# A change to a kernel

A Trainium2 kernel in raw Bass. Each change is traced through the code before it is run; then its result is given, and at the end why.

## The inputs

From the reference program:

~~~python
D_MODEL = 1024
BATCH = 1
SEQ = 1024
DEPTH = 2
GRID_W = 64
Q_BLOCK = 128
HEAD_DIM = 64
EPS = 1e-6
ROPE_THETA = 10000.0
A_HEADS = 8
A_KV_HEADS = 2
A_GROUPS = A_HEADS // A_KV_HEADS
A_Q = A_HEADS * HEAD_DIM
A_KV = A_KV_HEADS * HEAD_DIM
A_OUT = A_Q
B_HEADS = 8
B_NOPE = 64
B_ROPE = 32
B_V = 64
B_Q_LORA = 256
B_KV_LORA = 128
B_OUT = B_HEADS * B_V
C_HEADS = 16
C_KV_HEADS = 4
C_GROUPS = C_HEADS // C_KV_HEADS
C_Q = C_HEADS * HEAD_DIM
C_KV = C_KV_HEADS * HEAD_DIM
WINDOW = 128
EVEN_IN = A_Q + 2 * A_KV + A_OUT + B_Q_LORA + B_KV_LORA + B_ROPE + B_OUT
EVEN_MIX = A_OUT + B_OUT
ODD_IN = C_Q + 2 * C_KV + C_Q
ODD_MIX = C_Q
N_EVEN = (DEPTH + 1) // 2
N_ODD = DEPTH // 2
DEPTH_2 = 1
CHUNK = 64
D_MIX = D_MODEL
D_LRU = D_MIX // 2
LRU_BLOCKS = 8
LRU_BLOCK = D_LRU // LRU_BLOCKS
CONV_WIDTH = 4
LRU_C = 8.0
GLA_HEADS = 4
GLA_DV = (D_MIX - D_LRU) // GLA_HEADS
GLA_DK = GLA_DV // 2
GLA_K = GLA_HEADS * GLA_DK
GLA_V = GLA_HEADS * GLA_DV
GATE_RANK = 16
GATE_TAU = 16.0
def setup_inputs(seed=0):
    out = dict(first_inputs(seed))
    for name, value in second_inputs(seed + 1).items():
        if name != "x":
            out[name + "_2"] = value
    return out
def setup_inputs(seed=0):
    import zlib
    import numpy as np
    out = dict(_drawn_inputs(seed))
    spreads = {}
    factors = {'norm_w': 8.0,
     'a_q_norm': 8.0,
     'a_k_norm': 8.0,
     'b_q_lora_norm': 8.0,
     'b_kv_lora_norm': 8.0,
     'c_sink': 8.0,
     'norm1_2': 2.899,
     'lru_ba_2': 36.326,
     'lru_bi_2': 32.542,
     'gla_b_alpha_2': 8.0,
     'gla_norm_2': 6.818,
     'norm2_2': 4.29,
     'final_norm_2': 7.767,
     'conv_b_2': 3.217}
    for name, (base, spread) in spreads.items():
        noise = np.random.default_rng([zlib.crc32(name.encode()), seed]).standard_normal(out[name].shape)
        drawn = base * np.exp(spread * noise) if base else spread * noise
        out[name] = __import__('jax').numpy.asarray(drawn.astype(out[name].dtype))
    for name, factor in factors.items():
        out[name] = (out[name] * factor).astype(out[name].dtype)
    return out
~~~

## The kernel

This version passes the check below. Parts that the changes do not touch are left out, as marked.

~~~python
from contextlib import ExitStack
import numpy as np
import concourse.bass as bass
from concourse import mybir
F32 = mybir.dt.float32
F32R = mybir.dt.float32r
ALU = mybir.AluOpType
ACT = mybir.ActivationFunctionType
AX_X = mybir.AxisListType.X
P = 128
SEQ = 1024
DM = 1024
TT = SEQ // P
DT = DM // P
HALF = 512
HD = 64
EPS = 1e-6
GRID_W = 64
# ... lines 19 to 33 left out
def shape_constants():
# ... lines 35 to 43 left out
    row, col = tok // GRID_W, tok % GRID_W
# ... lines 45 to 47 left out
    at = angles(tok, B_ROPE)
# ... lines 49 to 56 left out
    at, where = 0, {}
# ... lines 58 to 64 left out
    def up(self, *key, by=1):
        self.n += by
        self.values[key] = self.n
        return self.sem, by
    def landed(self, *key):
        return self.up(*key, by=16)
    def at(self, *key):
        return self.sem, (1 if self.known is None else self.known[key])
# ... lines 73 to 79 left out
    def up(self, *key):
        return self.chain.up(self.name, *key)
    def at(self, *key):
        return self.chain.at(self.name, *key)
def rows(i, n=P):
    return slice(i * n, (i + 1) * n)
def halves(h):
    return slice(h * HALF, (h + 1) * HALF)
def build(nc, d, where, known):
    pe, act, dve, pool, sp = nc.tensor, nc.scalar, nc.vector, nc.gpsimd, nc.sync
# ... lines 90 to 100 left out
    ps = ctx.enter_context(nc.psum_tensor("ps", [P, 8, HALF], F32))
    def pair(b, r=slice(0, P)):
        return ps[r, b:b + 2, :].rearrange("p b n -> p (b n)")
# ... lines 104 to 106 left out
    GS = place("GS", 1.0, [P, 2, DT])
    ONEC = place("ONEC", 1.0625, [P, 1])
    CS = place("CS", 1.09375, [P, DT])
    MS, SR, RC, RC2 = (place(n, 1.125 + 0.03125 * i, [P, TT]) for i, n in enumerate(("MS", "SR", "RC", "RC2")))
# ... lines 111 to 118 left out
    IDENT = place("IDENT", 2.0625, [P, P])
# ... lines 120 to 124 left out
    SQX = place("SQX", 35, [P, 3, SEQ])
# ... lines 126 to 135 left out
    FIRST = Stage(X, SQX, HH, HL)
    LAST = Stage(place("XF", 143.5, [P, DT, SEQ]), place("SQF", 67.25, [P, 3, SEQ]), None, None)
# ... lines 138 to 186 left out
        both = WH[:, s, 0:w.kt, 0:w.out]
# ... lines 188 to 216 left out
    def act_evict(t, dst, func=ACT.Copy, scale=1.0):
        act.wait_ge(*w_used.at(t))
        act.activation(dst, pair(2 * (t % 2), slice(0, tiles[t].out)), func, scale=scale).then_inc(*ev_act.up(t))
# ... lines 220 to 257 left out
    sq_made, sq_summed = signal("sq_made"), signal("sq_summed")
    tok_summed, ms_made, sr_made, rc_made = signal("tok_summed"), signal("ms_made"), signal("sr_made"), signal("rc_made")
    spread_made, spread_turned = signal("spread_made"), signal("spread_turned")
    def act_square(n, f, buffer=None, gain=1.0, made=sq_made, summed=sq_summed, at=FIRST):
        buffer = buffer or at.sq
        if f >= 2:
            act.wait_ge(*summed.at(n, f - 2))
        act.activation(buffer[:, f % 2, :], at.x[:, f, :], ACT.Square, scale=gain).then_inc(*made.up(n, f))
    def act_last_square(n, h, buffer=None, gain=1.0, made=sq_made, summed=sq_summed, at=FIRST):
        buffer, f = buffer or at.sq, DT - 1
        act.wait_ge(*summed.at(n, f - 2))
        act.activation(buffer[:, f % 2, halves(h)], at.x[:, f, halves(h)], ACT.Square, scale=gain).then_inc(*made.up(n, f, h))
    def dve_add_last_square(n, h, buffer=SQX, made=sq_made, summed=sq_summed):
# ... lines 271 to 273 left out
        dve.tensor_tensor(buffer[:, 2, halves(h)], buffer[:, 2, halves(h)], buffer[:, f % 2, halves(h)], ALU.add).then_inc(
            *summed.up(n, f, h))
    def dve_no_squares(n, buffer=SQX, summed=sq_summed):
        dve.memset(buffer[:, 2, :], 0.0).then_inc(*summed.up(n, -1))
    def dve_add_square(n, f, buffer=SQX, made=sq_made, summed=sq_summed):
        dve.wait_ge(*made.at(n, f))
        dve.wait_ge(*summed.at(n, f - 1))
        dve.tensor_tensor(buffer[:, 2, :], buffer[:, 2, :], buffer[:, f % 2, :], ALU.add).then_inc(*summed.up(n, f))
    def pe_stay_awake(n, bank):
        for _ in range(n):
            pe.matmul(ps[:, bank, 0:P], IDENT[:, :], IDENT[:, :], start=True, stop=True)
    def pe_token_sums(n, bank, buffer=SQX, summed=sq_summed, by_halves=True):
        if not by_halves:
            pe.wait_ge(*summed.at(n, DT - 1))
        for t in range(TT):
            if by_halves and t % 4 == 0:
                pe.wait_ge(*summed.at(n, DT - 1, t // 4))
            last = pe.matmul(ps[:, bank, t:t + 1], buffer[:, 2, rows(t)], ONEC[:, 0:1], start=True, stop=True)
        last.then_inc(*tok_summed.up(n))
    def act_root(n):
        act.wait_ge(*ms_made.at(n))
        act.activation(SR[:, :], MS[:, :], ACT.Sqrt).then_inc(*sr_made.up(n))
    def dve_inverse_root(n, sums, out):
        dve.tensor_scalar(MS[:, :], sums, 1.0 / DM, EPS, ALU.mult, ALU.add).then_inc(*ms_made.up(n))
        dve.wait_ge(*sr_made.at(n))
        dve.reciprocal(out[:, :], SR[:, :]).then_inc(*rc_made.up(n))
    def dve_spread(n, rc, at=FIRST, spot=None):
        spot = at.sq[:, 0, :] if spot is None else spot
        dve.wait_ge(*rc_made.at(n))
# ... lines 303 to 305 left out
    def pe_spread(n, at=FIRST, spot=None, bank=6):
# ... lines 307 to 345 left out
    def dve_last_residual(t, gate=None, at=FIRST):
        f = DT - 1
        dve.wait_ge(*w_used.at(t))
        for h in range(2):
            dve.scalar_tensor_tensor(at.x[:, f, halves(h)], ps[:, 2 * (t % 2) + h, :], gate[:, f:f + 1] if gate is not None else 1.0,
                                     at.x[:, f, halves(h)], ALU.mult, ALU.add).then_inc(*(ev_dve.up(t) if h else ev_dve.up(t, 0)))
# ... lines 352 to 382 left out
    col, packs = {}, []
# ... lines 384 to 393 left out
        col[name] = COLB[:, r0 + j:r0 + j + 1]
# ... lines 395 to 405 left out
    def sp_mod_rows(n):
# ... lines 407 to 409 left out
        sp.dma_start(MKW[:, n % 2, :], d["ada_w"][layer, rows(k), part * DM:(part + 1) * DM]).then_inc(*mk_loaded[n % 2].landed(n))
# ... lines 411 to 428 left out
    def dve_mod_part(m):
# ... lines 430 to 432 left out
        dve.tensor_tensor(MOD[:, c], ps[:, 6, 0:DT], col["ada_b"][:, c], ALU.add).then_inc(*mod_made.up("part", m))
# ... lines 434 to 436 left out
    def dve_mod_gain(layer):
        dve.scalar_tensor_tensor(GS[:, layer, :], MOD[:, 24 * layer + 8:24 * layer + 16], 1.0,
                                 col["norm_w"][:, 8 * layer:8 * layer + 8], ALU.add, ALU.mult).then_inc(
            *mod_made.up(layer, "gain"))
        dve.wait_ge(*mod_made.at(layer, "gain"))
    def sp_start():
        sp.dma_start(IDENT[:, :], const("ident")).then_inc(*ident_in.landed())
# ... lines 444 to 449 left out
        for k in range(DT):
            if k >= 4:
                sp.wait_ge(*awk_used.at(k - 4))
            sp.dma_start(AWK[:, k % 4, :], d["ada_w"][0, rows(k), 0:2 * DM]).then_inc(*awk_loaded[k % 4].landed(k))
    def pe_start():
# ... lines 455 to 457 left out
        pe.transpose(ps[:, 4, P:2 * P], PACKB[:, :], IDENT[:, :]).then_inc(*packs_turned.up())
# ... lines 459 to 477 left out
    def act_start():
        for t in range(TT):
# ... lines 480 to 482 left out
            act.activation(SQX[:, t % 2, :], XIN[:, t, :], ACT.Square, accum_out=S1[:, t:t + 1]).then_inc(*sums_made.up(t))
            if t == 2:
                act.wait_ge(*cols_copied.at())
                act.activation(CS[:, :], col["c"], ACT.Silu).then_inc(*cs_made.up())
# ... lines 487 to 506 left out
    def dve_start():
# ... lines 508 to 517 left out
        dve.tensor_scalar(MS[:, :], S1[:, :], 1.0 / DM, EPS, ALU.mult, ALU.add).then_inc(*ms_made.up(0))
        dve_row_block(2)
        dve.wait_ge(*sr_made.at(0))
        dve.reciprocal(RC[:, :], SR[:, :]).then_inc(*rc_made.up(0))
# ... lines 522 to 531 left out
        dve.tensor_tensor(MOD[:, 0:16], ps[:, 4, 0:16], col["ada_b"][:, 0:16], ALU.add).then_inc(*mod_made.up(0, "sum", "first"))
        dve.wait_ge(*mod_made.at(0, "sum", "first"))
# ... lines 534 to 549 left out
    def act_modulate():
        act.wait_ge(*mod_made.at(0, "gain"))
        for f in range(DT):
            if f % 2 == 0:
# ... lines 554 to 556 left out
                act.activation(T1[:, 0, :], XN[:, f, :], ACT.Identity, bias=MOD[:, f:f + 1],
                               scale=GS[:, 0, f:f + 1]).then_inc(*act_scaled.up(f))
# ... lines 559 to 624 left out
    def act_rope_copy(t, r, gain, rows_=slice(0, P), square=True, G=None):
        g = (G if G is not None else RG0)[rows_, (r + 1) % 2, :]
        act.wait_ge(*w_used.at(t))
        if not square:
            act.activation(g, pair(2 * (t % 2), rows_), ACT.Copy, scale=gain).then_inc(*ev_act.up(t))
            return
        act.activation(g, pair(2 * (t % 2), rows_), ACT.Copy, scale=gain).then_inc(*rope_copied.up(r))
        act.activation(RSQ[rows_, r % 2, :], pair(2 * (t % 2), rows_), ACT.Square).then_inc(*ev_act.up(t))
# ... lines 633 to 641 left out
    def dve_rope_norm(r):
        ms, sr, rc = (SMR[:, j, :] for j in range(3))
        dve.tensor_scalar(ms, ps[:, 4, 0:2 * TT], 1.0 / HD, EPS, ALU.mult, ALU.add).then_inc(*rope_ms.up(r))
        dve.wait_ge(*rope_sr.at(r))
        dve.reciprocal(rc, sr).then_inc(*rope_rc.up(r))
# ... lines 647 to 649 left out
    def act_rope_root(r):
        act.wait_ge(*rope_ms.at(r))
        act.activation(SMR[:, 1, :], SMR[:, 0, :], ACT.Sqrt).then_inc(*rope_sr.up(r))
# ... lines 653 to 713 left out
    def act_latent(c):
# ... lines 715 to 717 left out
        act.activation(SQ2[:, c, :], pair(2 * (t % 2)), ACT.Square).then_inc(*ev_act.up(t))
    def act_latent_roots():
        for n in range(2):
            act.wait_ge(*lat_ms.at(n))
            act.activation(SML[:, n, 1, :], SML[:, n, 0, :], ACT.Sqrt).then_inc(*lat_sr.up(n))
# ... lines 723 to 726 left out
    def act_even_proj():
# ... lines 728 to 730 left out
        for j, t in enumerate(EVEN_PROJ):
# ... lines 732 to 762 left out
            elif j == 4:
                act.wait_ge(*w_used.at(t))
                act.activation(RWD[0:B_ROPE, :], pair(2 * (t % 2), slice(B_ROPE, 2 * B_ROPE)), ACT.Copy).then_inc(
# ... lines 766 to 785 left out
    def dve_latent_sums():
# ... lines 787 to 789 left out
        dve.tensor_tensor(S1[:, :], ps[:, 4, 0:TT], S1[:, :], ALU.add).then_inc(*lat_ms.up("both"))
        dve.wait_ge(*lat_ms.at("both"))
        dve.tensor_scalar(SML[:, 0, 0, :], S1[:, :], 1.0 / B_QL, EPS, ALU.mult, ALU.add).then_inc(*lat_ms.up(0))
        dve.wait_ge(*lat_summed.at(2))
        dve.tensor_scalar(SML[:, 1, 0, :], ps[:, 6, 0:TT], 1.0 / B_KVL, EPS, ALU.mult, ALU.add).then_inc(*lat_ms.up(1))
        for n in range(2):
            dve.wait_ge(*lat_sr.at(n))
            dve.reciprocal(SML[:, n, 2, :], SML[:, n, 1, :]).then_inc(*lat_rc.up(n))
# ... lines 798 to 811 left out
    def dve_even_proj():
        dve_modulate()
        dve.tensor_scalar(QKG[:, 0:4], col["a_q_norm"].to_broadcast([P, 4]), HD ** -0.5, None, ALU.mult)
        dve.tensor_copy(QKG[:, 4:5], col["a_k_norm"]).then_inc(*qk_gains.up())
# ... lines 816 to 1006 left out
    def dve_dense(D):
        g = D.tag
        for s in range(N + 6):
# ... lines 1010 to 1022 left out
            if 3 <= s < N + 2 and s % 2 == 1:
# ... lines 1024 to 1028 left out
                dve.reciprocal(RI[:, c], RS[:, c]).then_inc(*ri_done.up(g, pg))
# ... lines 1030 to 1245 left out
    def dve_t_inverse(D, u):
        g = D.tag
        dve.wait_ge(*t_sums.at(g, u))
        dve.reciprocal(D.INV[:, :], ps[:, t_sums_bank(u), :]).then_inc(*t_inverse.up(g, u))
    def add_t_part(eng, D, u, k):
        g = D.tag
        eng.wait_ge(*t_exp.at(g, u, k, 1))
        if k == 1:
# ... lines 1254 to 1257 left out
            first = D.PT[:, 0, :, :]
        else:
# ... lines 1260 to 1262 left out
            first = D.SUM[u % 2][:, :, :]
        eng.tensor_tensor(D.SUM[u % 2][:, :, :], first, D.PT[:, k, :, :], ALU.add).then_inc(
# ... lines 1265 to 1535 left out
    def dve_even_out():
# ... lines 1537 to 1546 left out
        dve.wait_ge(*tok_summed.at(1))
# ... lines 1548 to 1649 left out
        bank = q % 8
# ... lines 1651 to 1665 left out
    def pe_odd_proj():
# ... lines 1667 to 1669 left out
        for q in range(len(O_STEPS)):
            pe_odd_product(q)
            if q < 2:
                pe.wait_ge(*ev_act.at(ODD_KV[2 + q]))
                for t in range(TT):
                    last = pe.transpose(pair(4 + 2 * q)[:, rows(t)], VFC[:, q, rows(t)], IDENT[:, :])
                last.then_inc(*vc_turned.up(q))
    def act_odd_high(o):
        for i in range(2):
# ... lines 1679 to 1685 left out
            c = slice(2 * i, 2 * i + 2)
# ... lines 1687 to 1701 left out
    def act_odd_copies(q):
        j, o = O_STEPS[q]
        act.wait_ge(*od_used.at(q))
        for g, n, sign in O_SHARES[o]:
            if od_sharers(j, g, n)[0] == o:
# ... lines 1707 to 1712 left out
                act.activation(od_out(j, g, n), ps[:, q % 8, :], ACT.Copy, scale=float(sign)).then_inc(*od_copied.up(j, o, g, n))
# ... lines 1714 to 1718 left out
    def act_odd_proj():
# ... lines 1720 to 1724 left out
        act.activation(SP8[:, 0, :], col["lambda"], ACT.Abs).then_inc(*soft.up("abs"))
        act.wait_ge(*soft.at("abs"))
        act.activation(SP8[:, 1, :], SP8[:, 0, :], ACT.Exp, scale=-1.0).then_inc(*soft.up("exp"))
        for i in range(2):
            act_evict(ODD_KV[i], KC[:, i, :], scale=HD ** -0.5)
# ... lines 1730 to 1783 left out
    def dve_odd_sum(o):
        for i in range(2):
            c, e = slice(2 * i, 2 * i + 2), slice(DT // 2 + 2 * i, DT // 2 + 2 * i + 2)
# ... lines 1787 to 1804 left out
    def dve_odd_low(o):
        for i in range(2):
            c = slice(2 * i, 2 * i + 2)
# ... lines 1808 to 1810 left out
    def dve_odd_adds(q):
        j, o = O_STEPS[q]
        for g, n, sign in O_SHARES[o]:
            sharers = od_sharers(j, g, n)
            i = sharers.index(o)
# ... lines 1816 to 1823 left out
    def dve_softplus():
        lam, terms = col["lambda"], 9
# ... lines 1826 to 1828 left out
        dve.reciprocal(SP8[:, 3, :], SP8[:, 2, :]).then_inc(*soft.up("over"))
# ... lines 1830 to 1877 left out
    C_RS, C_RI, C_NM = (place(n, 117.5 + 0.03125 * i, [P, 2, 4]) for i, n in enumerate(("C_RS", "C_RI", "C_NM")))
# ... lines 1879 to 1899 left out
    def pe_c_scores(g):
        i, n = g // TT, g % TT
        lo, hi, _ = window(n)
        w, keys = (hi - lo) * P, slice(lo * P, hi * P)
# ... lines 1904 to 1917 left out
    def pe_c_turn(g):
# ... lines 1919 to 1921 left out
        for k in range(nk):
# ... lines 1923 to 1926 left out
            for e in range(2):
                for p in range(2):
                    last = pe.transpose(ps[:, 4 + k, rows(2 * e + p)], C_PR[g % 2][:, 2 * p + e, rows(3 - nk + k)], IDENT[:, :])
            last.then_inc(*c_turned.up(g, k))
    def pe_c_spread(g):
# ... lines 1932 to 1934 left out
        for p in range(2):
            last = pe.transpose(ps[:, 7, rows(2 + p)], C_RID[g % 2][:, rows(p)], IDENT[:, :])
# ... lines 1937 to 1947 left out
        last = len(O_STEPS)
# ... lines 1949 to 1981 left out
    def dve_c_inverse(g):
# ... lines 1983 to 1985 left out
        dve.reciprocal(C_RI[:, g % 2, :], C_RS[:, g % 2, :]).then_inc(*c_inverse.up(g))
# ... lines 1987 to 2020 left out
    def act_c_raise(g, p, e):
# ... lines 2022 to 2027 left out
        act.activation(C_PR[g % 2][:, hd, c0:WIN + 1], C_SB[:, hd, c0:WIN + 1], ACT.Exp, bias=C_NM[:, g % 2, hd:hd + 1],
                       scale=-1.0, accum_out=C_RS[:, g % 2, hd:hd + 1]).then_inc(*c_raised.up(g, p, e))
# ... lines 2030 to 2098 left out
    def act_raw_high(f):
# ... lines 2100 to 2103 left out
        act.activation(HH[:, f, :], X[:, f, :], ACT.Copy, scale=GAINS[:, f:f + 1]).then_inc(*raw_high.up(f))
# ... lines 2105 to 2108 left out
    def pe_odd_out():
        pe_stay_awake(7, 0)
        pe.wait_ge(*c_mixed.at(NG - 1))
        pe_stay_awake(9, 2 * (ODD_OUT[0] % 2))
# ... lines 2113 to 2115 left out
    def act_odd_out():
        act.wait_ge(*c_mixed.at(NG - 1))
        act_split_mix(1, mix_of)
        def gained(f, h=None):
            gain = col["final_norm"][:, f:f + 1]
            if h is None:
                act_square("gained", f, SQG, gain, sg_made, sg_summed)
            else:
                act_last_square("gained", h, SQG, gain, sg_made, sg_summed)
        for f, t in enumerate(ODD_OUT[:-1]):
            act_high(t + 1)
            act.wait_ge(*ev_dve.at(t))
            act_square(2, f)
# ... lines 2129 to 2140 left out
        act_root("gained")
        act_root(2)
# ... lines 2143 to 2147 left out
    def dve_odd_out():
        dve.wait_ge(*c_mixed.at(NG - 1))
        dve_split_mix(1, mix_of)
        dve_no_squares(2)
        dve_no_squares("gained", SQG, sg_summed)
        dve.tensor_tensor(GAINS[:, :], col["final_norm"], col["norm1"], ALU.mult).then_inc(*gains_made.up())
        dve.wait_ge(*x_back.at(1))
        for f, t in enumerate(ODD_OUT[:-1]):
            dve_residual(t, f, MOD[:, 40:48])
            dve_add_square(2, f)
            dve_add_square("gained", f, SQG, sg_made, sg_summed)
# ... lines 2159 to 2168 left out
        dve.wait_ge(*tok_summed.at("gained"))
        dve.tensor_scalar(RC2[:, :], ps[:, 4, 0:TT], EPS / DM, EPS * EPS, ALU.mult, ALU.add).then_inc(*rc_squared.up())
        dve.wait_ge(*rc_squared.at())
        dve.scalar_tensor_tensor(MS[:, :], ps[:, 5, 0:TT], 1.0 / DM, RC2[:, :], ALU.mult, ALU.add).then_inc(*ms_made.up("gained"))
        dve.wait_ge(*sr_made.at("gained"))
        dve.reciprocal(RC2[:, :], SR[:, :]).then_inc(*rc_made.up("gained"))
        dve_spread("gained", RC2)
        dve_inverse_root(2, ps[:, 4, 0:TT], RC)
        dve_spread(2, RC, spot=SQX[:, 1, :])
        dve.wait_ge(*gains_made.at())
    VT, SS, VG = place("VT", 3, [P, TT, GLA_V]), place("SS", 19, [P, 2, NCH, P]), place("VG", 19, [P, 4, SEQ])
    ZT, INS, LA0 = place("ZT", 35, [P, SEQ]), place("INS", 39, [P, SEQ]), place("LA0", 43, [P, SEQ])
    BD, LX, QG = place("BD", 47, [P, 4, 2, P]), place("LX", 51, [P, 2, SEQ + 3]), place("QG", 51, [P, 2, SEQ])
    CV, RG, INV, AG, E2 = (place(n, 59.25 + 4 * i, [P, SEQ]) for i, n in enumerate(("CV", "RG", "INV", "AG", "E2")))
    IG = place("IG", 103.5, [P, SEQ])
    GATE = place("GATE", 71.25, [P, 2, SEQ])
# ... lines 2185 to 2190 left out
    Q_SCALE = (GLA_K // GLA_HEADS) ** -0.5
    S_PROJ = S_LRU + [S_Z16] + S_KEY + S_VAL + S_QRY + S_GATES
# ... lines 2193 to 2196 left out
    lru_conv, lru_ix, lru_sq, lru_x, lru_h = signal("lru_dve").steps("conv", "ix", "sq", "x", "h")
# ... lines 2198 to 2203 left out
    o_sq, o_sr = signal("o_act").steps("sq", "sr")
    o_moved, o_ms, o_rc, o_spread, o_done, gate_mixed = signal("o_dve").steps("moved", "ms", "rc", "spread", "done", "mixed")
# ... lines 2206 to 2221 left out
    def pe_recurrent(t):
# ... lines 2223 to 2230 left out
        for m in range(2):
            for h in range(2):
                last = pe.matmul(ps[:, 4 + 2 * m + h, :], BD[:, t, m, :], CV[:, halves(h)], start=True, stop=True)
        last.then_inc(*lru_mm.up(t))
    def pe_log_gates():
# ... lines 2236 to 2238 left out
        for f in range(2):
            for h in range(2):
                last = pe.matmul(ps[:, 4 + 2 * f + h, :], WAL[0:32, rows(f)], ZT[0:32, halves(h)], start=True, stop=True)
            last.then_inc(*gla_mm.up(f))
    def pe_turn_keys(f):
        pe.wait_ge(*gla_kd.at(f))
        for t in range(TT):
            last = pe.transpose(pair(4 + 2 * f)[:, rows(t)], T3[f][:, rows(t)], IDENT[:, :])
        last.then_inc(*kd_turned.up(f))
    def pe_turn_values(f):
# ... lines 2249 to 2253 left out
        for t in range(TT):
            last = pe.transpose(pair(4 + 2 * (f % 2))[:, rows(t)], VG[:, f, rows(t)], IDENT[:, :])
# ... lines 2256 to 2283 left out
    def pe_output_sums(hd):
        pe.wait_ge(*o_sq.at(hd))
        pe.wait_ge(*o_moved.at(hd))
        for t in range(TT):
            last = pe.matmul(ps[:, 4 + 2 * (hd % 2), t:t + 1], OS[hd % 2][:, rows(t)], ONEC[:, 0:1], start=True, stop=True)
        last.then_inc(*o_sums.up(hd))
    def pe_output_spread(hd):
        pe.wait_ge(*o_spread.at(hd))
        for t in range(TT):
            last = pe.transpose(pair(4 + 2 * (hd % 2))[:, rows(t)], OS[hd % 2][:, rows(t)], IDENT[:, :])
        last.then_inc(*o_turned.up(hd))
    def pe_second_proj():
# ... lines 2296 to 2315 left out
        first, second = S_PROJ[0], S_PROJ[1]
# ... lines 2317 to 2319 left out
        for k in range(3):
            feature(first, k)
        for k in range(3):
            feature(second, k)
            if k == 1:
                pe_token_sums(2, 4)
            elif k == 2:
                pe_token_sums("gained", 5, SQG, sg_summed)
        for k in range(3, DT):
            feature(first, k)
# ... lines 2330 to 2336 left out
    def act_recurrent(t):
# ... lines 2338 to 2340 left out
        act.activation(RG[:, :], pair(4), ACT.Sigmoid, bias=col["lru_ba"][:, t:t + 1]).then_inc(*lru_r.up(t))
        if t:
            act.wait_ge(*lru_h.at(t - 1))
        act.activation(IG[:, :], pair(6), ACT.Sigmoid, bias=col["lru_bi"][:, t:t + 1]).then_inc(*lru_i.up(t))
        act.wait_ge(*lru_r.at(t))
        act.activation(AG[:, :], RG[:, :], ACT.Exp, scale=NSP[:, 0, t:t + 1])
        act.activation(E2[:, :], RG[:, :], ACT.Exp, scale=NSP[:, 1, t:t + 1]).then_inc(*lru_e.up(t))
        act.wait_ge(*lru_e.at(t))
        act.activation(RG[:, :], RG[:, :], ACT.Tanh, scale=NSP[:, 2, t:t + 1]).then_inc(*lru_th.up(t))
    def act_recurrent_root(t):
        act.wait_ge(*lru_sq.at(t))
        act.activation(RG[:, :], E2[:, :], ACT.Sqrt).then_inc(*lru_rt.up(t))
    def act_log_gates():
        for f in range(2):
            act.wait_ge(*gla_mm.at(f))
            act.activation(LA[f][:, :], pair(4 + 2 * f), ACT.Identity, bias=col["b_alpha"][:, f:f + 1]).then_inc(*gla_z.up(f))
    def act_log_sigmoid(f):
# ... lines 2358 to 2360 left out
        act.activation(T3[f][:, :], T3[f][:, :], ACT.Exp, scale=-1.0).then_inc(*gla_exp.up(f))
        act.wait_ge(*gla_exp.at(f))
        act.activation(T3[f][:, :], T3[f][:, :], ACT.Ln, bias=1.0).then_inc(*gla_ln.up(f))
    def act_decay(f):
        act.wait_ge(*gla_left.at(f))
        end = BC[:, :].rearrange("p (c t) -> p c t", t=CHUNK)[:, :, CHUNK - 1:CHUNK]
        act.activation(DEC[:, f, :].unsqueeze(2), end, ACT.Exp, scale=1.0 / GATE_TAU).then_inc(*gla_dec.up(f))
        act.activation(T3[f][:, :], T3[f][:, :], ACT.Exp, scale=1.0 / GATE_TAU).then_inc(*gla_decay.up(f))
# ... lines 2369 to 2372 left out
    def act_output_squares(hd):
# ... lines 2374 to 2376 left out
        act.activation(OS[hd % 2][:, :], pair(4 + 2 * (hd % 2)), ACT.Square).then_inc(*o_sq.up(hd))
    def act_output_root(hd):
        act.wait_ge(*o_ms.at(hd))
        act.activation(SM[:, hd % 2, 1, :], SM[:, hd % 2, 0, :], ACT.Sqrt).then_inc(*o_sr.up(hd))
# ... lines 2381 to 2431 left out
    def dve_evict_scaled(j):
        t = S_PROJ[j]
        dst, scale = (GATE[:, j % 2, :], 1.0) if j >= 13 else (QG[:, j - 11, :], Q_SCALE) if j >= 11 else (VG[:, j - 7, :], 1.0) \
            if j >= 7 else (KG[:, j - 5, :], 1.0) if j >= 5 else (ZT[0:32, :], 1.0) if j == 4 else (LX[:, j % 2, 3:SEQ + 3], 1.0)
        r = slice(0, 32) if j == 4 else slice(0, P)
# ... lines 2437 to 2451 left out
        dve.scalar_tensor_tensor(dst, pair(2 * (t % 2), r), scale, INV[r, :], ALU.mult, ALU.mult).then_inc(*ev_dve.up(t))
    def dve_conv(t):
        w = col["conv_w"]
# ... lines 2455 to 2457 left out
        dve.tensor_scalar(CV[:, :], LX[:, t % 2, 3:SEQ + 3], w[:, 12 + t:13 + t], col["conv_b"][:, t:t + 1], ALU.mult,
# ... lines 2459 to 2506 left out
    def dve_output_move(hd):
        dve.wait_ge(*o_sq.at(hd))
        dve.tensor_scalar(MIX[:, 4 + hd, :], pair(4 + 2 * (hd % 2)), col["gla_norm"], None, ALU.mult).then_inc(*o_moved.up(hd))
    def dve_output_norm(hd):
        small = SM[:, hd % 2, :, :]
        dve.wait_ge(*o_sums.at(hd))
        dve.tensor_scalar(small[:, 0, :], ps[:, 4 + 2 * (hd % 2), 0:TT], 1.0 / P, EPS, ALU.mult, ALU.add).then_inc(*o_ms.up(hd))
        dve.wait_ge(*o_sr.at(hd))
        dve.reciprocal(small[:, 2, :], small[:, 1, :]).then_inc(*o_rc.up(hd))
# ... lines 2516 to 2532 left out
    def dve_second_proj():
# ... lines 2534 to 2541 left out
        for f in range(DT):
            dve.scalar_tensor_tensor(X[:, f, :], X[:, f, :], col["final_norm"][:, f:f + 1], SCALE, ALU.mult,
# ... lines 2544 to 2577 left out
    def sp_second_out():
# ... lines 2579 to 2581 left out
        sp.dma_start(LAST.x[:, 0:2, :], d["spill"][:, 0:2, :]).then_inc(*x_first.landed())
        sp.dma_start(LAST.x[:, 2:DT, :], d["spill"][:, 2:DT, :]).then_inc(*x_back.landed(2))
        for t in S_OUT[2:]:
            sp_weights(t)
    def pe_second_out():
        for f, t in enumerate(S_OUT):
            pe_tile(t, HM, LM, made=(lambda k: m_low.at(2, k)) if f == 0 else None)
        pe_stay_awake(8, 4)
        pe_token_sums(3, 4, LAST.sq)
        pe_stay_awake(5, 5)
        pe_spread(3, LAST)
        pe_stay_awake(13, 0)
    def act_second_out():
# ... lines 2595 to 2598 left out
        act_out_tiles(S_OUT, 3, more, at=LAST)
        act_root(3)
# ... lines 2601 to 2604 left out
    def dve_second_out():
        dve_no_squares(3, LAST.sq)
        for f, t in enumerate(S_OUT):
# ... lines 2608 to 2613 left out
            dve_residual(t, f, at=LAST)
            dve_add_square(3, f, LAST.sq)
        dve_last_residual(t, at=LAST)
        for h in range(2):
            dve_add_last_square(3, h, LAST.sq)
        dve.wait_ge(*tok_summed.at(3))
        dve_inverse_root(3, ps[:, 4, 0:TT], RC)
        dve_spread(3, RC, LAST)
    NPAIR, NPROD, RING, HK, NPLAIN = D_FF // P, 7, 6, DT // 2, 2
# ... lines 2623 to 2635 left out
    OW = place("OW", 131.5, [P, DM])
# ... lines 2637 to 2643 left out
    ow_loaded, ow_high, ow_low = signal("ow_loaded"), signal("ow_high"), signal("ow_low")
    a_high, a_low, y_done, y_added = signal("a_high"), signal("a_low"), signal("y_done"), signal("y_added")
    LAST_Y, N1, N2 = NPAIR - 2, halves(0), halves(1)
    def buffers(j):
        return A_OW[1 if j == NPAIR - 1 else 0]
# ... lines 2649 to 2655 left out
    CHUNKS = slice(0, 2), slice(2, 4)
# ... lines 2657 to 2673 left out
    def sp_ffn():
        sp_pair(0)
        for j in range(NPAIR):
            if j:
                sp_pair(j)
                sp.wait_ge(*ow_low.at(j - 1))
# ... lines 2680 to 2705 left out
    def dve_block(f):
        c, i = divmod(f, HK)
        dve.scalar_tensor_tensor(RAW[c][:, :, i, :], LAST.x[:, f, :].rearrange("p (n t) -> p n t", n=2), col["norm2"][:, f:f + 1],
# ... lines 2709 to 2778 left out
    def pe_ffn_out(j, n, first=True, last=True):
        ah, al, owh, owl = buffers(j)
        if n == 0:
            pe.wait_ge(*ow_low.at(j))
            pe.wait_ge(*a_high.at(j, last_half(j)))
        for m, (w, x) in enumerate(((owh, ah), (owl, ah), (owh, al))):
            if n == 0 and m == 2:
                pe.wait_ge(*a_low.at(j, last_half(j)))
            for h in range(2):
                done = pe.matmul(ps[:, 4 + 2 * (n % 2) + h, :], w[:, rows(n)], x[:, halves(h)], start=(first and m == 0),
                                 stop=(last and m == 2))
        return done
    def pe_y_free(r, n):
        if n >= 2:
            pe.wait_ge(*y_added.at(r, n - 2))
        elif r:
            pe.wait_ge(*y_added.at(r - 1, n + DT - 2))
    def pe_y(r, n):
        pe_y_free(r, n)
        pe_ffn_out(r, n).then_inc(*y_done.up(r, n))
    def pe_ffn():
        for k in range(DT - 2):
            for g in range(2):
                pe_plain(0, g, k)
        for g in range(2):
            for k in range(DT - 2, DT):
                pe_plain(0, g, k)
        for j in range(1, NPLAIN):
            for o in range(4):
                for k in range(HK * (o % 2), HK * (o % 2 + 1)):
                    pe_plain(j, o // 2, k)
                pe_y(j - 1, 2 * o)
                pe_y(j - 1, 2 * o + 1)
        for j in range(NPLAIN, NPAIR):
            for o in range(NPROD):
                pe_product(j, o)
# ... lines 2815 to 2834 stand in the diff
            act.wait_ge(*y_done.at(j - 1, DT - 1))
        act.activation(buffers(j)[0][:, halves(h)], CU[:, halves(h)], ACT.Copy).then_inc(*a_high.up(j, h))
    def act_copy_products(j, o):
        act.wait_ge(*ws_used.at(at_use(j, o)))
        for i, dst in enumerate({M3: (CG[:, N2], CU[:, N2]), M5: (CG[:, N1],), M2: (CU[:, N1],)}[o]):
            act.wait_ge(*(product_made if o == M5 or i == 0 and o == M3 else a_low).at(j - 1, last_half(j - 1)))
            act.activation(dst, ps[:, BANK[o], :], ACT.Copy).then_inc(*m_copied.up(j, o, i))
    def act_out_high(j):
        act.wait_ge(*ow_loaded.at(j))
        if j == NPAIR - 1:
            act.wait_ge(*ws_used.at(at_use(j, M5)))
        elif j:
            act.wait_ge(*y_done.at(j - 1, DT - 1))
        act.activation(buffers(j)[2][:, :], OW[:, :], ACT.Copy).then_inc(*ow_high.up(j))
    def act_silu(j):
        act.wait_ge(*ws_used.at(at_use(j, 1)))
        if j:
            act.wait_ge(*product_made.at(j - 1, 1))
        act.activation(CG[:, :], pair(0), ACT.Silu).then_inc(*silu_made.up(j))
    def act_silu_half(j, h):
        act.wait_ge(*m_added.at(j, "3+5" if h else "gate"))
        act.activation(CG[:, halves(h)], CG[:, halves(h)], ACT.Silu).then_inc(*silu_made.up(j, h))
    def act_ffn():
        for f in range(DT):
            act_block_high(f)
            if f in (3, 4):
                act_weight_high(1, f - 3)
        act_out_high(0)
        act_silu(0)
        act_weight_high(1, 2)
# ... lines 2865 to 2902 left out
    def pool_out_low(j):
        pool.wait_ge(*ow_high.at(j))
        pool.tensor_tensor(buffers(j)[3][:, :], OW[:, :], buffers(j)[2][:, :].bitcast(F32), ALU.subtract).then_inc(*ow_low.up(j))
# ... lines 2906 to 2932 left out
    def dve_add(j, name, after, dst, a, b, op=ALU.add, copied=None, waits=()):
# ... lines 2934 to 2940 left out
        bank = [ps[:, b, :] for b in range(4)]
# ... lines 2942 to 2959 left out
    def dve_product(j, h):
        if j < NPLAIN:
            dve.wait_ge(*silu_made.at(j))
            dve.wait_ge(*ws_used.at(at_use(j, 3)))
            dve.tensor_tensor(CU[:, halves(h)], ps[:, 2 + h, :], CG[:, halves(h)], ALU.mult).then_inc(*product_made.up(j, h))
        else:
            dve.wait_ge(*silu_made.at(j, h))
            dve.wait_ge(*m_added.at(j, ("2+4", "value")[h]))
            dve.tensor_tensor(CU[:, halves(h)], CU[:, halves(h)], CG[:, halves(h)], ALU.mult).then_inc(*product_made.up(j, h))
    def dve_a_low(j, h):
        dve.wait_ge(*a_high.at(j, h))
        dve.tensor_tensor(buffers(j)[1][:, halves(h)], CU[:, halves(h)], buffers(j)[0][:, halves(h)].bitcast(F32),
                          ALU.subtract).then_inc(*a_low.up(j, h))
    def dve_y(r, n):
        dve.wait_ge(*y_done.at(r, n))
        dve.tensor_tensor(LAST.x[:, n, :], pair(4 + 2 * (n % 2)), LAST.x[:, n, :], ALU.add).then_inc(*y_added.up(r, n))
    def dve_ffn():
# ... lines 2977 to 2980 left out
            if f:
                dve_block_low(f - 1)
        dve_operand_sum(M3)
        dve_operand_sum(M4)
        dve_operand_low(M3)
        for j in range(NPLAIN):
            if j:
                dve_operand_sum(M1)
                for n in range(DT):
                    dve_y(j - 1, n)
                    if n == 1:
                        dve_operand_sum(M6)
                    elif n == 3:
                        dve_operand_low(M6)
            dve_product(j, 0)
            dve_product(j, 1)
            dve_a_low(j, 0)
            dve_a_low(j, 1)
        dve_operand_low(M4)
        for j in range(NPLAIN, NPAIR):
            for o in range(1, NPROD):
                dve_after(j, o)
                if j <= LAST_Y and o <= 4:
                    dve_y(j - 1, 2 * o - 2)
                    dve_y(j - 1, 2 * o - 1)
                if j == NPLAIN:
                    if o == M5:
                        dve_operand_low(M1)
                    elif o == M2:
# ... lines 3010 to 3072 stand in the diff
        sp_b_proj()
        sp_even_out()
        sp_odd_proj()
        sp_odd_out()
        sp_second_proj()
        sp_second_out()
        sp_ffn()
        sp_end()
    def tensor_engine():
        pe_start()
        pe_even_proj()
        pe_attention_a()
        pe_b_proj()
        pe_attention_b()
        pe_even_out()
        pe_odd_proj()
        pe_attention_c()
        pe_odd_out()
        pe_second_proj()
        pe_second_out()
        pe_ffn()
        pe_end()
    def scalar_engine():
        act_start()
        act_even_proj()
        act_attention_a()
        act_b_proj()
        act_attention_b()
        act_even_out()
        act_odd_proj()
# ... lines 3103 to 3146 left out
def kernel(**inputs):
# ... lines 3148 to 3152 left out
    def program(known):
        nc = bacc.Bacc("TRN2", target_bir_lowering=False, num_devices=1)
        d = {name: nc.dram_tensor(f"in_{name}", a.shape, F32, kind="ExternalInput").ap() for name, a in arrays.items()}
        d["out"] = nc.dram_tensor("out_x", (1, SEQ, DM), F32, kind="ExternalOutput").ap()
# ... lines 3157 to 3163 left out
~~~

## The check

Each version is built for the chip and then run in the instruction-level simulator with its race detector on. The run must end, and the outputs must be finite and agree with the reference within bounds. A version can fail by a data race, a semaphore race, a deadlock, NaN or inf, wrong values, a read of memory that it has not written, or a refusal by the build. The simulator fills memory that was never written with NaN and refuses most reads of bytes that still belong to an earlier tile.

## Change 1, to the kernel above

~~~diff
--- before.py
+++ after.py
@@ -2815,20 +2815,6 @@
                 if j <= LAST_Y and 1 <= o <= 4:
                     pe_y(j - 1, 2 * o - 2)
                     pe_y(j - 1, 2 * o - 1)
-        r = LAST_Y
-        for n in range(2):
-            pe_y_free(r, n)
-            pe_ffn_out(r, n, last=False)
-        for n in range(DT):
-            if n >= 2:
-                pe_y_free(r, n)
-                pe_ffn_out(r, n, last=False)
-            pe_ffn_out(r + 1, n, first=False).then_inc(*y_done.up(r, n))
-            if n >= 2:
-                for t in range(2):
-                    pe_end_turn(t, n - 2)
-        for t in range(2):
-            pe_end_turn(t, DT - 2)
     def act_a_high(j, h):
         act.wait_ge(*product_made.at(j, h))
         if 1 <= j < NPAIR - 1:
@@ -3010,63 +2996,160 @@
                         dve_operand_sum(M7)
                     elif o == M6:
                         dve_operand_low(M7)
-        for n in range(DT):
-            dve_y(LAST_Y, n)
-            if n == 0:
-                dve_no_squares(4, LAST.sq)
-            else:
-                dve_add_square(4, n - 1, LAST.sq)
     OUT = place("OUT", 3, [P, TT, DM])
     XG = place("XG", 175.5, [P, DT, SEQ])
     stored, out_turned = signal("stored"), signal("out_turned")
     x_gained, out_act = signal("end_act").steps("gained", "out")
     out_dve = signal("out_dve")
-    PAIRS = (0, 2, 6, 4)
+    PAIRS = (0, 2, 4, 6)
+    ORDER = [(n, h) for h in (1, 0) for n in range(DT)]
+    NBANK, SUMS = 3, 7
     def out_scaled(t):
         return (out_act if t % 2 else out_dve).at(t)
     def sp_end():
         out_rows = d["out"][0].rearrange("(t p) n -> t p n", p=P)
-        for t in range(TT):
+        for t in (4, 5, 6, 7, 0, 1, 2, 3):
             sp.wait_ge(*out_scaled(t))
             sp.dma_start(out_rows[t], OUT[:, t, :]).then_inc(*stored.landed(t))
-        sp.wait_ge(*stored.at(TT - 1))
+        sp.wait_ge(*stored.at(3))
+    def last_bank(n, h):
+        return 4 + ORDER.index((n, h)) % NBANK
+    def pe_last_pair(j, n, h, first=True, last=True):
+        ah, al, owh, owl = buffers(j)
+        if n == 0:
+            pe.wait_ge(*ow_low.at(j))
+            pe.wait_ge(*a_high.at(j, h))
+        for m, (w, x) in enumerate(((owh, ah), (owl, ah), (owh, al))):
+            if n == 0 and m == 2:
+                pe.wait_ge(*a_low.at(j, h))
+            done = pe.matmul(ps[:, last_bank(n, h), :], w[:, rows(n)], x[:, halves(h)], start=(first and m == 0),
+                             stop=(last and m == 2))
+        return done
+    def pe_last_start(i):
+        n, h = ORDER[i]
+        pe.wait_ge(*(y_added.at(LAST_Y, *ORDER[i - NBANK]) if i >= NBANK else y_added.at(LAST_Y - 1, DT - 1)))
+        pe_last_pair(LAST_Y, n, h, last=False)
+    def pe_last_out(i):
+        n, h = ORDER[i]
+        if i >= NBANK:
+            pe_last_start(i)
+        pe_last_pair(LAST_Y + 1, n, h, first=False).then_inc(*y_done.up(LAST_Y, n, h))
     def pe_end_turn(t, f):
-        pe.wait_ge(*x_gained.at(f))
+        pe.wait_ge(*x_gained.at(f, t // 4))
         return pe.transpose(pair(PAIRS[t % 4])[:, rows(f)], XG[:, f, rows(t)], IDENT[:, :])
+    def pe_half_sums(h):
+        pe.wait_ge(*sq_summed.at(4, DT - 2, h))
+        pe.wait_ge(*sq_made.at(4, DT - 1, h))
+        for t in range(4 * h, 4 * h + 4):
+            for i, slot in enumerate((2, (DT - 1) % 2)):
+                last = pe.matmul(ps[:, SUMS, t:t + 1], LAST.sq[:, slot, rows(t)], ONEC[:, 0:1], start=(i == 0), stop=(i == 1))
+        last.then_inc(*tok_summed.up(4, h))
+    def pe_whole_turn(t, free):
+        pe.wait_ge(*free)
+        for f in range(DT):
+            last = pe_end_turn(t, f)
+        last.then_inc(*out_turned.up(t))
     def pe_end():
-        pe.wait_ge(*y_added.at(LAST_Y, DT - 2))
-        pe_stay_awake(10, 5)
-        for t in range(2):
+        for i in range(NBANK):
+            pe_last_start(i)
+        for n in range(DT):
+            pe_last_out(n)
+            if n >= 2:
+                for t in (4, 5):
+                    pe_end_turn(t, n - 2)
+        for n in range(DT):
+            pe_last_out(DT + n)
+            if n == 0:
+                for t in (4, 5):
+                    pe_end_turn(t, DT - 2)
+            elif n == 1:
+                pe_half_sums(1)
+                for t in (4, 5):
+                    pe_end_turn(t, DT - 1).then_inc(*out_turned.up(t))
+            elif n in (4, 5):
+                pe_whole_turn(n + 2, out_scaled(n))
+        for t in (0, 1):
+            pe.wait_ge(*out_scaled(t + 6))
+            for f in range(DT - 1):
+                pe_end_turn(t, f)
+        pe_half_sums(0)
+        for t in (0, 1):
             pe_end_turn(t, DT - 1).then_inc(*out_turned.up(t))
-        pe_token_sums(4, 4, LAST.sq, by_halves=False)
-        for t in range(2, TT):
-            if t == 2:
-                pe.wait_ge(*y_added.at(LAST_Y, DT - 1))
-            elif t == 3:
-                pe.wait_ge(*ms_made.at(4))
-            else:
-                pe.wait_ge(*out_scaled(t - 4))
-            for f in range(DT):
-                last = pe_end_turn(t, f)
-            last.then_inc(*out_turned.up(t))
+        pe_whole_turn(2, y_added.at(LAST_Y, DT - 1, 0))
+        pe_whole_turn(3, ms_made.at(4, 0))
+    def act_last_block(n, h):
+        act.wait_ge(*y_added.at(LAST_Y, n, h))
+        if n >= 2:
+            act.wait_ge(*sq_summed.at(4, n - 2, h))
+        act.activation(LAST.sq[:, n % 2, halves(h)], LAST.x[:, n, halves(h)], ACT.Square).then_inc(*sq_made.up(4, n, h))
+        act.activation(XG[:, n, halves(h)], LAST.x[:, n, halves(h)], ACT.Copy, scale=col["final2"][:, n:n + 1]).then_inc(
+            *x_gained.up(n, h))
+    def act_half_root(h):
+        c = slice(4 * h, 4 * h + 4)
+        act.wait_ge(*ms_made.at(4, h))
+        act.activation(SR[:, c], MS[:, c], ACT.Sqrt).then_inc(*sr_made.up(4, h))
+    def act_scaled_out(t):
+        act.wait_ge(*rc_made.at(4, t // 4))
+        act.wait_ge(*out_turned.at(t))
+        act.activation(OUT[:, t, :], pair(PAIRS[t % 4]), ACT.Copy, scale=RC[:, t:t + 1]).then_inc(*out_act.up(t))
     def act_end():
-        for f in range(DT):
-            act.wait_ge(*y_added.at(LAST_Y, f))
-            act_square(4, f, at=LAST)
-            act.activation(XG[:, f, :], LAST.x[:, f, :], ACT.Copy, scale=col["final2"][:, f:f + 1]).then_inc(*x_gained.up(f))
-        act_root(4)
-        act.wait_ge(*rc_made.at(4))
-        for t in range(1, TT, 2):
-            act.wait_ge(*out_turned.at(t))
-            act.activation(OUT[:, t, :], pair(PAIRS[t % 4]), ACT.Copy, scale=RC[:, t:t + 1]).then_inc(*out_act.up(t))
+        for n in range(DT):
+            act_last_block(n, 1)
+        for n in range(DT):
+            act_last_block(n, 0)
+            if n == 1:
+                act_half_root(1)
+            elif n == 2:
+                act_scaled_out(5)
+            elif n == 5:
+                act_scaled_out(7)
+        act_half_root(0)
+        act_scaled_out(1)
+        act_scaled_out(3)
+    def dve_last_y(n, h):
+        dve.wait_ge(*y_done.at(LAST_Y, n, h))
+        dve.tensor_tensor(LAST.x[:, n, halves(h)], ps[:, last_bank(n, h), :], LAST.x[:, n, halves(h)], ALU.add).then_inc(
+            *y_added.up(LAST_Y, n, h))
+    def dve_half_square(f, h):
+        total = LAST.sq[:, 2, halves(h)]
+        dve.wait_ge(*sq_made.at(4, f, h))
+        if f:
+            dve.wait_ge(*sq_summed.at(4, f - 1, h))
+            dve.tensor_tensor(total, total, LAST.sq[:, f % 2, halves(h)], ALU.add).then_inc(*sq_summed.up(4, f, h))
+        else:
+            dve.tensor_copy(total, LAST.sq[:, 0, halves(h)]).then_inc(*sq_summed.up(4, f, h))
+    def dve_half_mean(h):
+        c = slice(4 * h, 4 * h + 4)
+        dve.wait_ge(*tok_summed.at(4, h))
+        dve.tensor_scalar(MS[:, c], ps[:, SUMS, c], 1.0 / DM, EPS, ALU.mult, ALU.add).then_inc(*ms_made.up(4, h))
+    def dve_half_inverse(h):
+        c = slice(4 * h, 4 * h + 4)
+        dve.wait_ge(*sr_made.at(4, h))
+        dve.reciprocal(RC[:, c], SR[:, c]).then_inc(*rc_made.up(4, h))
+    def dve_scaled_out(t):
+        dve.wait_ge(*rc_made.at(4, t // 4))
+        dve.wait_ge(*out_turned.at(t))
+        dve.tensor_scalar(OUT[:, t, :], pair(PAIRS[t % 4]), RC[:, t:t + 1], None, ALU.mult).then_inc(*out_dve.up(t))
     def dve_end():
-        dve_add_square(4, DT - 1, LAST.sq)
-        dve.wait_ge(*tok_summed.at(4))
-        dve_inverse_root(4, ps[:, 4, 0:TT], RC)
-        dve.wait_ge(*rc_made.at(4))
-        for t in range(0, TT, 2):
-            dve.wait_ge(*out_turned.at(t))
-            dve.tensor_scalar(OUT[:, t, :], pair(PAIRS[t % 4]), RC[:, t:t + 1], None, ALU.mult).then_inc(*out_dve.up(t))
+        for n in range(DT):
+            dve_last_y(n, 1)
+            if n:
+                dve_half_square(n - 1, 1)
+        for n in range(DT):
+            dve_last_y(n, 0)
+            if n:
+                dve_half_square(n - 1, 0)
+            if n == 1:
+                dve_half_mean(1)
+            elif n == 2:
+                dve_half_inverse(1)
+                dve_scaled_out(4)
+            elif n == 5:
+                dve_scaled_out(6)
+        dve_half_mean(0)
+        dve_half_inverse(0)
+        dve_scaled_out(0)
+        dve_scaled_out(2)
     def sync_engine():
         sp_start()
         sp_even_proj()
~~~

### Trace

1. Inventory, in the diff's order.
 - `pe_ffn` loses its tail: the LAST_Y and LAST_Y+1 products and the early turns of t = 0, 1.
 - `dve_ffn` loses the LAST_Y additions, the memset of `LAST.sq` slot 2 and seven square sums.
 - `PAIRS` goes from (0, 2, 6, 4) to (0, 2, 4, 6). `ORDER` lists 16 (n, h) items, half 1 first. `NBANK` = 3, `SUMS` = 7.
 - `sp_end` stores rows 4..7, then 0..3, on `stored`.
 - New PE functions: `last_bank`, `pe_last_pair`, `pe_last_start`, `pe_last_out`, `pe_half_sums`, `pe_whole_turn` and a new `pe_end`. They use banks 0 to 7.
 - ACT and DVE ends are rewritten by halves over `LAST.sq`, `XG`, `MS`, `SR`, `RC`, `OUT`, with `y_done`, `y_added`, `sq_made`, `sq_summed`, `x_gained` keyed by half.

2. The removed tail and the first new products. The old waits were `pe_y_free`, `ow_low`, `a_high` and `a_low`. For i = 0, 1, 2 the new code waits on `y_added.at(LAST_Y - 1, DT - 1)`, the last reader of the earlier y ring in banks 4..7. DVE adds that ring in order n = 0..7, so banks 4 to 7 are all free then. `pe_last_pair` waits `ow_low.at(j)` and `a_high.at(j, h)` at n == 0, for h = 1 at i = 0 and h = 0 at i = 8, and `a_low.at(j, h)` before its third product. Each operand half has a wait before its first read.

3. The ring of the last products. `last_bank` gives 4 + index % 3: index 0→4, 1→5, 2→6, 3→4, 9→4, 10→5, 11→6, 12→4, 13→5, 14→6, 15→4. Index 3 starts after `y_added` of index 0, index 12 after index 9, index 13 after index 10. So the ring alone is safe. Each group opens with start=True and covers a whole bank, and its second part adds with `first=False`. No other group opens in that bank between the two parts for index 0, 1, 2, since those three use different banks. That closes the accumulation question.

4. Could `LAST.sq` go wrong without the memset? `dve_half_square(0, h)` does `tensor_copy(total, ...)`, so slot 2 of that half is written before f = 1 adds to it. ACT waits `sq_summed.at(4, n - 2, h)` before reusing slot n % 2. f = 7 is never added by DVE; `pe_half_sums` adds slot 1 by a second matmul with start=False in the same column, after `sq_summed(4, 6, h)` and `sq_made(4, 7, h)`. The two matmuls of a column are adjacent, so a later column's start, which clears the bank's bits, does not come between them. The sum is complete.

5. Banks 0..3 before the first turns. t = 4 and 5 use `PAIRS[0]` = 0 and `PAIRS[1]` = 2, so banks 0..3. The first turn waits `x_gained.at(0, 1)`, raised in `act_end` after all of `act_ffn`, and after `y_added(LAST_Y, 0, 1)`, which DVE raises after all of `dve_ffn`. The earlier DVE readers of these banks come before that addition on the same engine, so its increment covers them. No fault is seen there.

6. The turns of t = 6 and 7. In the half-0 loop the lines are `elif n in (4, 5):` and `pe_whole_turn(n + 2, out_scaled(n))`. Trip n = 4 turns t = 6 after `out_scaled(4)`; trip n = 5 turns t = 7 after `out_scaled(5)`. Those waits free the pairs of t = 4 and t = 5, which are banks 0, 1 and 2, 3. Where do the turns write? `pe.transpose(pair(PAIRS[t % 4])[:, rows(f)], ...)`: 6 % 4 = 2 and `PAIRS[2]` = 4, so t = 6 writes banks 4 and 5. 7 % 4 = 3 and `PAIRS[3]` = 6, so t = 7 writes banks 6 and 7. The ring of step 3 is still running in banks 4, 5 and 6.

7. Question: are the ring's values in banks 4 and 5 already read when t = 6 is turned? Just before, PE issued `pe_last_out(12)`: item (4, 0), bank 4. DVE reads bank 4 in `dve_last_y(4, 0)`. Its order is `dve_last_y(2, 0)`, `dve_half_square(1, 0)`, `dve_half_inverse(1)`, `dve_scaled_out(4)`, `dve_last_y(3, 0)`, `dve_half_square(2, 0)`, `dve_last_y(4, 0)`. `out_scaled(4)` is raised two trips of DVE work before the read of bank 4. The turn's other waits are `x_gained.at(f, 1)`, since 6 // 4 = 1, and these are half 1 only; f = 7 was already met by the t = 4 turns. Nothing makes PE wait for `y_added(LAST_Y, 4, 0)` before it overwrites bank 4 at rows(0)..rows(3).

8. Could the read be ordered otherwise? DVE's read waits `y_done(LAST_Y, 4, 0)`, raised by PE before the turn, so that wait orders the read after the product and not before or after the turn. The write by transpose and the read by DVE touch the same bytes of bank 4 with no order. The Trainium skill's PSUM page states that a TensorE write and a VectorE access in the same bank and quadrant at one time is a collision, with no arbitration by the hardware. The suspicion stands.

9. The next trip. `pe_last_start(13)` waits only `y_added` of index 10 and writes bank 5 with start=True. Bank 5 holds the second half of the t = 6 turn, which `dve_scaled_out(6)` reads after `dve_last_y(5, 0)` at n == 5. So the turn is overwritten by the product even in PE program order, and `OUT[:, 6, 512:1024]` would be wrong whenever the run got that far. Likewise t = 7 writes bank 6 over banks used by index 14 and read by `act_scaled_out(7)` unordered with that product.

10. The rest, briefly. `pe_whole_turn(2, y_added.at(LAST_Y, DT - 1, 0))` frees banks 4..6 for t = 2, and `ms_made.at(4, 0)` frees bank 7 for t = 3. t = 0 and 1 wait `out_scaled(6)` and `out_scaled(7)`, which would match t = 6 and 7 in banks 0..3; the printed index puts them elsewhere. The latest readers of banks 0..3 precede those waits on the same engines, so t = 0, 1 are ordered.

11. Deadlock: at n = 4 PE needs `out_scaled(4)`, which needs `rc_made(4, 1)`, `sr_made(4, 1)` and item index 10, all issued earlier by PE. `out_scaled(5)` needs ACT after its block n = 2. No cycle is found. `stored.at(3)` is the last increment, so the final wait covers all eight stores.

12. Weighing: the unordered PE write of bank 4 against the DVE read of index 12 follows on every schedule from missing waits, so the race detector should meet it before any output comparison. The wrong values of step 9 come after it. The forecast is a data race in PSUM.

Verdict before the run: it fails with a data race (chance of passing: 4 in 100).

### Result

The version failed with a data race.

~~~text
PsumBankConflict: PSUM bank conflict (core 0): PE WRITE(ps) and the earlier DVE READ(ps) both use PSUM bank 4, partitions 0-31, and nothing orders them: the earlier instruction is DVE instruction #1787 and engine PE is only synchronized with DVE instructions through #1784.
Prior Instruction I-21300 : DVE TensorTensor wait:S[y_done]>=173 out=[dt.float32@XF_85_set+4096:[[8192, 128], [1, 512]]] in=[dt.float32@ps_set+2048:[[4096, 128], [1, 512]], dt.float32@XF_85_set+4096:[[8192, 128], [1, 512]]] op=AluOpType.add  update:S[y_added]++1
Current Instruction I-13473 :  PE Matmult wait:S[end_act]>=1 out=[dt.float32@ps_set+2048:[[4096, 128], [1, 128]]] in=[dt.float32@IDENT_71_set:[[128, 128], [1, 128]], dt.float32@XG_269_set+768:[[8192, 128], [1, 128]]] start_tensor_calc=True stop_tensor_calc=True is_transpose=True tile_size=(128, 128) tile_position=(0, 0) 
~~~

## Trying a fix

Steps 6 and 7 found it: PE I-13473 is the t = 6, f = 0 turn (`XG`+768) into bank 4; DVE #1787 reads item (4, 0); PE knows only #1784, `out_scaled(4)`. Rows 6 and 7 need the banks their waits free, 0 to 3.

~~~diff
--- before.py
+++ after.py
@@ -3002,5 +3002,5 @@
     x_gained, out_act = signal("end_act").steps("gained", "out")
     out_dve = signal("out_dve")
-    PAIRS = (0, 2, 4, 6)
+    PAIRS = (0, 2, 4, 6, 0, 2, 0, 2)
     ORDER = [(n, h) for h in (1, 0) for n in range(DT)]
     NBANK, SUMS = 3, 7
@@ -3037,5 +3037,5 @@
     def pe_end_turn(t, f):
         pe.wait_ge(*x_gained.at(f, t // 4))
-        return pe.transpose(pair(PAIRS[t % 4])[:, rows(f)], XG[:, f, rows(t)], IDENT[:, :])
+        return pe.transpose(pair(PAIRS[t])[:, rows(f)], XG[:, f, rows(t)], IDENT[:, :])
     def pe_half_sums(h):
         pe.wait_ge(*sq_summed.at(4, DT - 2, h))
@@ -3092,5 +3092,5 @@
         act.wait_ge(*rc_made.at(4, t // 4))
         act.wait_ge(*out_turned.at(t))
-        act.activation(OUT[:, t, :], pair(PAIRS[t % 4]), ACT.Copy, scale=RC[:, t:t + 1]).then_inc(*out_act.up(t))
+        act.activation(OUT[:, t, :], pair(PAIRS[t]), ACT.Copy, scale=RC[:, t:t + 1]).then_inc(*out_act.up(t))
     def act_end():
         for n in range(DT):
@@ -3130,5 +3130,5 @@
         dve.wait_ge(*rc_made.at(4, t // 4))
         dve.wait_ge(*out_turned.at(t))
-        dve.tensor_scalar(OUT[:, t, :], pair(PAIRS[t % 4]), RC[:, t:t + 1], None, ALU.mult).then_inc(*out_dve.up(t))
+        dve.tensor_scalar(OUT[:, t, :], pair(PAIRS[t]), RC[:, t:t + 1], None, ALU.mult).then_inc(*out_dve.up(t))
     def dve_end():
         for n in range(DT):
~~~

Rows 4, 6, 0 now follow one another in banks 0 and 1, rows 5, 7, 1 in banks 2 and 3, each after the previous row's `out_scaled`. Banks 4 to 6 stay with the ring until row 2, bank 7 with the sums until row 3. Waits are unchanged and give no cycle. The remaining risk is `OUT` at 3 overlapping a left-out buffer that is still in use; row 4 was written before the stop without a report. A pass is likely. Chance of passing: 88 in 100.

The patched version passed the check.

The run confirms the cause in simulation only; the patched version was not run on a chip. The patch cures the fault: with rows 6 and 7 in banks 0 to 3, the waits already there cover every earlier reader. It adds no wait and gives up none of the change's interleaving. The pass also answers the forecast's guess about left-out buffers under `OUT`, for this check. The four hunks were run only together.

## Why change 1 failed

Two engines that touch one PSUM bank and quadrant need an order between them. The Trainium skill's PSUM page gives the rule and reports an error and wrong data on trn2. The same could happen here on a chip, since nothing orders the two accesses.

In the first kernel, `PAIRS[t % 4]` was protected from the ring's reads because the end turns into banks 4..7 came after `y_added.at(LAST_Y, DT - 1)`.

The trace in hindsight. Step 7 decided it: it reached the exact pair, item (4, 0) and the t = 6 turn in bank 4. Recounted, step 11 is wrong in one clause: PE issues index 10 and `tok_summed(4, 1)`, but `sr_made(4, 1)` is raised by ACT and `rc_made(4, 1)` by DVE. Its finding of no cycle stands.

The result settles steps 7 and 8. Step 9's second fault was not reached by the run, but follows from the printed order: `pe_last_start(13)` overwrites bank 5 before `dve_last_y(5, 0)`, which precedes `dve_scaled_out(6)`. The patched version lacks it, because t = 6 and 7 no longer use banks 4..7. Its pass in the simulator also supports steps 3 and 4 and step 11's finding of no cycle, whose lines the repair leaves alone apart from the pair index.

Step 5 leaned partly on left-out lines for the earlier readers of banks 0..3.

To carry over. When a change interleaves a new PSUM ring with writes chosen by another index table, tabulate the banks of both for each trip, and check that the waits up to each write cover the last access to that bank by every other engine in the quadrants it writes, not only the last reader of the bank the table was meant to give.
